# Conditioned sequence trunk with LRU, GLA and mLSTM branches and feed-forward

A Trainium2 kernel in Tile, and a series of changes to it. Each change is traced through the code, then its result is given.

The kernel normalises and modulates a 2048-wide input, runs three gated branches, merges them, and adds an output projection and a feed-forward network. `stream` loads weight groups on the SP queue, which `manual_schedule` keeps in written order, splits each into `hi` and `lo` on the Scalar and Vector engines, and accumulates three products per 128-row k tile in PSUM. Meanwhile `run` follows a step string: `L` loads one unit of conditioning weights into a borrowed raw tile, `C` advances a unit's F16 split, and `V` or `F` visits held units, multiplying them into the single `pa` bank. Raw tiles come from the id list in `slots` and share tags with activations, so a load waits until the tag's earlier tile has had its last access. `issue_after` adds same-engine ordering edges; apart from these and SP's order, ordering comes from data dependencies and tile slots.

## The inputs

The reference program's inputs, by name, type and shape:

~~~text
x_prompt: float32 [1, 256, 2048]
x_sample: float32 [8, 4, 2048]
c_prompt: float32 [1, 2048]
c_sample: float32 [8, 2048]
state_lru_h: float32 [1, 8, 1024]
state_lru_conv: float32 [1, 8, 3, 1024]
state_gla: float32 [1, 8, 4, 128, 256]
state_mlstm_C: float32 [1, 8, 4, 256, 256]
state_mlstm_n: float32 [1, 8, 4, 256]
state_mlstm_m: float32 [1, 8, 4]
state_mlstm_conv: float32 [1, 8, 3, 1024]
w_ada: float32 [1, 2048, 12288]
b_ada: float32 [1, 12288]
g_norm1: float32 [1, 2048]
g_norm2: float32 [1, 2048]
w_in: float32 [1, 2048, 12312]
lru_conv_w: float32 [1, 4, 1024]
lru_conv_b: float32 [1, 1024]
lru_w_a: float32 [1, 8, 128, 128]
lru_b_a: float32 [1, 1024]
lru_w_x: float32 [1, 8, 128, 128]
lru_b_x: float32 [1, 1024]
lru_lam: float32 [1, 1024]
gla_w_g2: float32 [1, 16, 512]
gla_b_g: float32 [1, 512]
gla_g_norm: float32 [1, 256]
ml_conv_w: float32 [1, 4, 1024]
ml_conv_b: float32 [1, 1024]
ml_w_q: float32 [1, 256, 4, 4]
ml_w_k: float32 [1, 256, 4, 4]
ml_w_v: float32 [1, 256, 4, 4]
ml_b_if: float32 [1, 8]
ml_g_norm: float32 [1, 256]
w_br_lru: float32 [1, 1024, 2048]
w_br_gla: float32 [1, 1024, 2048]
w_br_ml: float32 [1, 1024, 2048]
w_out: float32 [1, 2048, 2048]
w_ff1: float32 [1, 2048, 8192]
w_ff2: float32 [1, 8192, 2048]
g_final: float32 [2048]
~~~

## The kernel

This version passes the check below. Parts that the changes do not touch are left out, as marked.

~~~python
import math
from contextlib import ExitStack, nullcontext
import concourse.bass as bass
import concourse.tile as tile
from concourse import mybir
from concourse._compat import with_exitstack
F32 = mybir.dt.float32
F32R = mybir.dt.float32r
AF = mybir.ActivationFunctionType
ALU = mybir.AluOpType
AX = mybir.AxisListType
P = 128
D = 2048
KT = D // P
NP = 256
NB = 8
TS = 4
NS = NB * TS
N = NP + NS
EPS = 1e-6
BIG = 3.4028235e38
SH1, SC1, GT1, SH2, SC2, GT2 = range(6)
NPRE = 3
# ... lines 24 to 26 left out
CONSTS = [("ident", 128), ("eye", 32), ("bcol", 8), ("smask", 32), ("slo", 32),
          ("glo", 128), ("causal", 128), ("bdm", 128), ("hsel", 4), ("head", 4), ("half", 2)]
PARAMS = [("bada", 96), ("g1", 16), ("g2", 16), ("gf", 16),
# ... lines 30 to 38 left out
COFF, CW = _offsets(CONSTS)
POFF, PW = _offsets(PARAMS)
B_LRU, B_Q, B_GATE, B_MX, B_MO, B_MG = 0, 2, 6, 8, 10, 12
@with_exitstack
def trunk(ctx, tc, io):
    nc = tc.nc
    PSUM = bass.MemoryType.PSUM
    V, S, G, T, Q = nc.vector, nc.scalar, nc.gpsimd, nc.tensor, nc.sync
    cp = ctx.enter_context(tc.tile_pool(name="cp", bufs=1))
    big = ctx.enter_context(tc.tile_pool(name="big", bufs=1))
    wp = ctx.enter_context(tc.tile_pool(name="wp", bufs=3))
    sp = ctx.enter_context(tc.tile_pool(name="sp", bufs=2))
    pm = ctx.enter_context(tc.tile_pool(name="pm", bufs=4, space=PSUM))
    px = ctx.enter_context(tc.tile_pool(name="px", bufs=2, space=PSUM))
    pi = ctx.enter_context(tc.tile_pool(name="pi", bufs=1, space=PSUM))
    pa = ctx.enter_context(tc.tile_pool(name="pa", bufs=1, space=PSUM))
    ring = ctx.enter_context(tc.tile_pool(name="ring", bufs=1))
    ctx.enter_context(tc.manual_schedule(engines={mybir.EngineType.SP}))
    uid = [0]
    def nm(s):
        uid[0] += 1
        return f"{s}_{uid[0]}"
    def slot(i, dt=F32):
        return big.tile([P, 8, N], dt, tag=f"s{i}", name=nm(f"s{i}"))
    def flat(t):
        return t.rearrange("p a n -> p (a n)")
    def misc():
        return px.tile([P, 512], F32, tag="px", name=nm("px"))
    def longp():
        return pi.tile([P, 512], F32, tag="pi", name=nm("pi"))
    def sc(shape, tag, bufs=2):
        return sp.tile(shape, F32, tag=tag, name=nm(tag), bufs=bufs)
    con = cp.tile([P, CW], F32, tag="con", name="con")
    par = cp.tile([P, PW], F32, tag="par", name="par")
    first = 144
    G.dma_start(par[:, 0:first], io["par"][:, 0:first])
    def C(n):
        a, w = COFF[n]
        return con[:, a:a + w]
    def Pm(n):
        a, w = POFF[n]
        return par[:, a:a + w]
    ident, eye = C("ident"), C("eye")
    ones = cp.tile([P, P], F32, tag="ones", name="ones")
    V.memset(ones, 1.0)
    eps = cp.tile([P, 1], F32, tag="eps", name="eps")
    V.memset(eps, EPS)
    def row(n):
        return sp.tile([P, N], F32, tag=f"r_{n}", name=nm("row"), bufs=1)
    def t288(dt=F32):
        return sp.tile([P, N], dt, tag="t288", name=nm("t288"), bufs=5)
# ... lines 90 to 94 left out
    def head_bcast(p, r, w=N):
        def f(h):
            T.matmul(p[:, 0:w], ident[:, 32 * h:32 * h + 1].to_broadcast([P, P]), r[:, 0:w], start=True, stop=True)
        return f
    at = {"raw": (None,), "hi": (None,), "lo": (None,), "n": 0}
    bufs = {"raw": 3, "hi": 3, "lo": 3}
    def weight_tile(kind):
        i = at[kind][at["n"] % len(at[kind])]
        dt = F32 if kind == "raw" else F32R
        if i is None:
            return wp.tile([P, 1024], dt, tag=kind, name=nm(kind), bufs=bufs[kind])
        if i == "st":
            return sp.tile([P, 1028], dt, tag="st", name=nm("st"), bufs=2)[:, 0:1024]
        return flat(slot(i, dt))[:, 0:1024]
    def weight_tiles():
        at["n"] += 1
        return [weight_tile(n) for n in ("raw", "hi", "lo")]
    def stream(w, blk, act, kt, evac, g0=0, width=512, ahead=True, k0=0, kg=2, behind=None):
        nm_t = width // P
        pss = [pm.tile([P, 512], F32, tag="mm", name=nm("mm")) for _ in range(nm_t)]
        for g in range(k0 // kg, kt // kg):
            with tc.high_priority() if ahead else nullcontext():
                raw, hi, lo = (t.rearrange("p (k m) -> p k m", k=kg) for t in weight_tiles())
                Q.dma_start(raw, w[blk, g0 + g].rearrange("p (k m) -> p k m", k=kg))
                pace["hi"] = S.activation(hi, raw, AF.Copy)
                with tc.issue_after(behind.ins) if behind and g == 0 else nullcontext():
                    pace["lo"] = V.tensor_tensor(out=lo, in0=raw, in1=hi.bitcast(F32), op=ALU.subtract)
            def part(m, kk, i):
                k = kg * g + kk
                ps, ms = pss[m][:, :N], slice(m * P, (m + 1) * P)
                xh, xl = act(k)
                w, x = ((hi, xh), (hi, xl), (lo, xh))[i]
                pace["last"] = T.matmul(ps, w[:, kk, ms], x, start=k == k0 and i == 0, stop=k == kt - 1 and i == 2)
            if behind and g == 0:
                for i in range(3):
                    for kk in range(kg):
                        for m in range(nm_t):
                            with tc.issue_after(pace["last"].ins) if pace["last"] else nullcontext():
                                part(m, kk, i)
                yield
                continue
            if behind and g == 1:
                for m in range(nm_t):
                    for kk in range(kg):
                        for i in range(2):
                            with tc.issue_after(pace["last"].ins):
                                part(m, kk, i)
            for m in range(nm_t):
                for kk in range(kg):
                    for i in range(2 if behind and g == 1 else 0, 3):
                        part(m, kk, i)
                if g == kt // kg - 1:
                    with tc.high_priority():
                        evac(m, pss[m][:, :N])
            yield
    pace = {"every": (), "n": 0, "last": None}
    def every(p, skip=0):
        pace.update(every=p.split(), n=-skip)
    def run(gen):
        for _ in gen:
            if pace["every"]:
                if pace["n"] >= 0:
                    step(pace["every"][pace["n"] % len(pace["every"])])
                pace["n"] += 1
            for g in list(side):
                with tc.high_priority(), ExitStack() as behind:
                    for e in ("last", "lo", "hi", "prod"):
                        behind.enter_context(tc.issue_after(pace[e].ins))
                    if next(g, side) is side:
                        side.remove(g)
    side = []
    def beside(g):
        side.append(g)
        return g
    def finish(g):
        while g in side:
            if next(g, side) is side:
                side.remove(g)
    ct, th9 = (t288()[:, 0:KT * 9].rearrange("p (k c) -> p k c", k=KT) for _ in range(2))
# ... lines 174 to 176 left out
    silc = cp.tile([P, KT * 9 + 23], F32, tag="silc", name="silc")
    V.memset(silc[:, KT * 9:], 0.0)
    V.tensor_scalar(silc[:, 0:KT * 9].rearrange("p (k c) -> p k c", k=KT), th9, 0.5, None, ALU.mult)
    def words(a, i, dt):
        return a.bitcast(dt).rearrange("p (a two) -> p a two", two=2)[:, :, i]
    silp = cp.tile([P, KT * 32], BF16, tag="silp", name="silp")
    def silu_parts():
        o = silp.rearrange("p (k c) -> p k c", c=32)
        cols = KT * 9
        r, q = (t288()[:, 0:cols] for _ in range(2))
        G.memset(silp, 0.0)
        c3 = lambda a: a.rearrange("p (k c) -> p k c", k=KT)
        V.tensor_copy(o[:, :, 0:9], c3(words(silc[:, 0:cols], 1, BF16)))
        V.tensor_tensor(out=r, in0=silc[:, 0:cols], in1=words(silc[:, 0:cols], 1, BF16), op=ALU.subtract)
        V.tensor_copy(o[:, :, 9:18], c3(words(r, 1, BF16)))
        V.tensor_tensor(out=q, in0=r, in1=words(r, 1, BF16), op=ALU.subtract)
        V.tensor_copy(o[:, :, 18:27], c3(q))
    mod = cp.tile([P, 6, KT, 9], F32, tag="mod", name="mod")
    modf = mod.rearrange("p j k c -> p (j k c)")
    bada = Pm("bada").rearrange("p (j k) -> p j k", j=6)
    def by_feature(ps, h, n):
        t = t288()[:, 0:n]
        V.transpose(t, ps[:, 256 * h:256 * h + n])
        return t.rearrange("p (m c) -> p m c", c=32)
    slots = {"ids": (None,), "n": 1, "queue": Q}
    halves_of = {}
    def raw_tile():
        i = slots["ids"][slots["n"] % len(slots["ids"])]
        slots["n"] += 1
        if i is None:
            return [ring.tile([P, 2048], F32, tag="ag", name=nm("ag"))]
        if i in ("xh", "xl"):
            if i not in halves_of:
                halves_of[i] = flat(big.tile([P, KT, N], F32, tag=i, name=nm(i)))[:, 0:4096].rearrange("p (i m) -> p i m", i=2), [0, 1]
            t, turn = halves_of[i]
            turn.reverse()
            return [t[:, turn[0]]]
        if i == "st":
            return [sp.tile([P, 1028], F32, tag="st", name=nm("st"), bufs=2)[:, 0:1024] for _ in range(2)]
        return [flat(slot(i))[:, 0:2048]]
    def cond_product(name, load, each, cols, stat, finish):
        acc_ = []
        def products(raw, q):
            if not acc_:
                acc_.append(pa.tile([P, 512], F32, tag="pa", name=nm("pa")))
            ps = acc_[0]
            for i in range(each):
                k = each * q + i
                n = each // len(raw)
                views = [raw[i // n][:, cols * (i % n):cols * (i % n) + cols]] if n else raw
                w = cols // len(views)
                for h, v in enumerate(views):
                    v = v.rearrange("p (m j f) -> p j m f", j=4, f=32)
                    for j in range(4):
                        pace["prod"] = T.matmul(ps[32 * j:32 * j + 32, h * w // 4:(h + 1) * w // 4], stat(k), v[:, j],
                                                start=k == 0 and h == 0, stop=k == KT - 1, skip_group_check=True)
        def end():
            hs = range(-(-cols // 1024))
            with tc.high_priority():
                pvs = [by_feature(acc_[0], h, min(256, cols // 4 - 256 * h)) for h in hs]
            for h in hs:
                with tc.high_priority():
                    finish(h, pvs[h])
        n = KT // each
        for q in range(n):
            def ld(q=q):
                raw = raw_tile()
                load(raw, q)
                return raw
            yield name, ld, lambda raw, q=q: products(raw, q), end if q == n - 1 else None
    high = {"ids": (None,), "n": 0}
    def high_tile():
        i = high["ids"][high["n"] % len(high["ids"])]
        high["n"] += 1
        if i is None:
            return sp.tile([P, 2048], F16, tag="uh", name=nm("uh"), bufs=3)
        if "xl" not in high:
            high["xl"] = flat(big.tile([P, KT, N], F32, tag="xl", name=nm("xl")))[:, 0:4096].bitcast(F16)
        return high["xl"][:, 2048 * i:2048 * i + 2048]
    def cond_parts(name, load, each, finish):
        acc_ = []
        def parts(u, ks):
            e = [[sc([P, 1], "ue", 12) for _ in range(2)] for _ in u]
            for (w, h, c), (t, scale) in zip(u, e):
                S.activation(h, w, AF.Abs, accum_out=t)
                V.tensor_scalar(t.bitcast(I32), t.bitcast(I32), 0x7F800000, None, ALU.bitwise_and)
                V.tensor_scalar(t, t, 2.0 ** -86, 2.0 ** -14, ALU.max, ALU.mult)
                V.tensor_scalar(scale.bitcast(I32), t.bitcast(I32), -1, 254 << 23, ALU.mult, ALU.add)
                yield
            for (w, h, c), (t, scale), k in zip(u, e, ks):
                S.activation(h, w, AF.Copy, scale=scale)
                S.activation(c, silp[:, 32 * k:32 * k + 32], AF.Copy, scale=t)
                V.scalar_tensor_tensor(words(w, 0, F16), w, scale, h, ALU.mult, ALU.subtract)
                yield
        def products(u, q):
            if not acc_:
                acc_.append(pa.tile([P, 512], F32, tag="pa", name=nm("pa")))
            ps = acc_[0]
            for _ in u[1]:
                pass
            for i, (w, h, c) in enumerate(u[0]):
                a = 0 if each == 2 else 256 * i
                for n, v in enumerate((h, words(w, 0, F16))):
                    v = v.rearrange("p (m j f) -> p j m f", j=4, f=32)
                    for j in range(4):
                        pace["prod"] = T.matmul(ps[32 * j:32 * j + 32, a:a + 256], c, v[:, j], start=q == i == n == 0,
                                                stop=q == KT // each - 1 and n == 1, skip_group_check=True)
        def end():
            for h in range(3 - each):
                with tc.high_priority():
                    pv = by_feature(acc_[0], h, 256)
                    o = sc([P, 8, 9], "cor")
                    V.tensor_tensor(out=o, in0=pv[:, :, 9:18], in1=pv[:, :, 18:27], op=ALU.add)
                    V.tensor_tensor(out=pv[:, :, 0:9], in0=pv[:, :, 0:9], in1=o, op=ALU.add)
                    finish(h, pv)
        for q in range(KT // each):
            def ld(q=q):
                raw = raw_tile()
                load(raw, q)
                w = raw if len(raw) == 2 else [raw[0][:, 0:1024], raw[0][:, 1024:2048]]
                h = high_tile()
                u = [(w[i], h[:, 1024 * i:1024 * i + 1024], sp.tile([P, 32], BF16, tag="uc", name=nm("uc"), bufs=6)) for i in range(2)]
                return u, parts(u, [each * q + (i if each == 2 else 0) for i in range(2)])
            yield name, ld, lambda u, q=q: products(u, q), end if q == KT // each - 1 else None
    def ada_finish(kind, n=8):
        def finish(h, pv):
            r = slice(n * h, n * h + n)
            o = mod[:, kind, r, :]
            V.tensor_tensor(out=o, in0=pv[:, :, 0:9], in1=bada[:, kind, r].unsqueeze(2).to_broadcast([P, n, 9]), op=ALU.add)
            if kind in (SC1, SC2):
                gg = Pm("g1" if kind == SC1 else "g2")
                V.scalar_tensor_tensor(o, o, 1.0, gg[:, r].unsqueeze(2).to_broadcast([P, n, 9]), ALU.add, ALU.mult)
        return finish
    wada = {k: io["wada"][i] for i, k in enumerate((SH1, GT1, SH2, SC2, GT2))}
    def silu_c(k):
        return silc[:, 9 * k:9 * k + 32]
    def ada(kind):
        def load(raw, k):
            if len(raw) == 2:
                for h in range(2):
                    slots["queue"].dma_start(raw[h], wada[kind][h, k])
            else:
                slots["queue"].dma_start(raw[0].rearrange("p (h m) -> p h m", h=2), wada[kind][:, k].rearrange("h p m -> p h m"))
        return cond_product(kind, load, 1, 2048, silu_c, ada_finish(kind))
    def ada_half(name, kind, h, parts=False):
        def load(raw, q):
            for i, r in enumerate(raw):
                n = 2 // len(raw)
                a = 2 * q + n * i
                slots["queue"].dma_start(r.rearrange("p (k m) -> p k m", k=n), wada[kind][h, a:a + n].rearrange("k p m -> p k m"))
        if parts:
            return cond_parts(name, load, 2, lambda _, pv: ada_finish(kind)(h, pv))
        return cond_product(name, load, 2, 1024, silu_c, lambda _, pv: ada_finish(kind)(h, pv))
    def ada_quarter(name, h):
        def load(raw, q):
            n = 2048 // len(raw)
            for i, r in enumerate(raw):
                Q.dma_start(r, io["wsc"][h, q, :, n * i:n * i + n])
        return cond_product(name, load, 4, 512, silu_c, lambda _, pv: ada_finish(SC1, 4)(h, pv))
    def shift_product(dst, nb):
        def load(raw, k):
            slots["queue"].dma_start(raw[0][:, 0:512 * nb].rearrange("p (b m) -> p b m", b=nb),
                        io["win"][B_Q:B_Q + nb, k // 2, :, 512 * (k % 2):512 * (k % 2) + 512].rearrange("b p m -> p b m"))
        def add(h, o):
            n = o.shape[1]
            while h and shifts[0] in side:
                yield
            for m in range(n):
                d = dst[h][:, m, 0:NP]
                V.tensor_scalar(d, d, o[:, m, 0:1], None, ALU.add)
                yield
            d = smp(dst[h])[:, 0:n]
            G.tensor_tensor(out=d, in0=d, in1=o[:, :, 1:9].unsqueeze(3).to_broadcast([P, n, NB, TS]), op=ALU.add)
        def end(h, pv):
            o = sc([P, 8, 9], "cor")[:, 0:pv.shape[1]]
            V.tensor_copy(o, pv[:, :, 0:9])
            shifts.append(beside(add(h, o)))
        return cond_product("cor", load, 1, 512 * nb, lambda k: modf[:, (SH1 * KT + k) * 9:(SH1 * KT + k) * 9 + 32], end)
    done = set()
    held = []
    shifts = []
    def units():
        for h in range(4):
            yield from ada_quarter(f"sc{h}", h)
        yield from ada_half("sh0", SH1, 0)
        yield from ada_half("sh1", SH1, 1)
        yield from shift_product((qk, vv), NPRE)
        yield from ada(GT1)
        for h in range(2):
            yield from ada_half(f"sj{h}", SH2, h, h == 1)
        for h in range(2):
            yield from ada_half(f"sm{h}", SC2, h, h == 1)
        for h in range(2):
            yield from ada_half(f"gt{h}", GT2, h, h == 1)
    left = units()
    also = {}
    def load_one():
        u = next(left, None)
        if u:
            held.append((u[0], u[1](), u[2], u[3]))
    late = []
    def evaluate():
        while late:
            late.pop()()
    def visit(n=99):
        evaluate()
        for _ in range(min(n, len(held))):
            name, raw, products, end = held.pop(0)
            products(raw)
            if end:
                done.add(name)
                if name == "gt0":
                    late.append(end)
                else:
                    end()
    def step(cs):
        for c in cs:
            if c == "L":
                load_one()
            elif c == "E":
                evaluate()
            elif c == "C":
                with tc.issue_after(pace["hi"].ins), tc.issue_after(pace["lo"].ins):
                    next((0 for u in held if len(u[1]) == 2 and next(u[1][1], 1) is None), 0)
            elif c in "VF":
                with tc.high_priority(), tc.issue_after(pace["last"].ins):
                    visit(4 if c == "F" else 99)
            elif c in also:
                also[c]()
    def drain(n):
        while n not in done:
            if not held:
                load_one()
            names = [u[0] for u in held]
            visit(len(names) - names[::-1].index(n) if n in names else 99)
    def sumsq(ps, x, k, s):
        if k == 0:
            S.activation(s, x, AF.Square)
            return
        sq = t288()
        pace["sq"] = S.activation(sq, x, AF.Square)
        if k < KT - 3:
            G.tensor_tensor(out=s, in0=s, in1=sq, op=ALU.add)
            sq = s
        elif k == KT - 3:
            pair.append(sq)
        elif k == KT - 2:
            V.tensor_tensor(out=sq, in0=sq, in1=pair.pop(), op=ALU.add)
        if k in (KT - 4, KT - 2, KT - 1):
            pace["sum"] = T.matmul(ps[:, :N], ones, sq, start=k == KT - 4, stop=k == KT - 1)
    pair = []
    def sumsq_last(ps, x, k, s):
# ... lines 429 to 432 left out
        else:
            pair.append(sq)
        if k == KT - 1:
            with tc.issue_after(pace["last"].ins):
                for i, q in enumerate(pair):
                    T.matmul(ps[:, :N], ones, q, start=i == 0, stop=i == 4)
    def inv_sqrt(r, src, **ka):
        with tc.high_priority():
            t = t288()
            V.transpose(t, src)
# ... lines 443 to 447 left out
    def rstd_of(ps):
        return inv_sqrt(row("lf"), ps[:, :N], bias=eps, scale=1.0 / D)
    def smp(a):
        return a[..., NP:N].rearrange("p k (b t) -> p k b t", b=NB)
    def split(dst_h, dst_l, src):
        n = src.shape[1]
        step = 2 if len(src.shape) == 3 else n
        for a in range(0, n, step):
            r = slice(a, min(a + step, n))
            S.activation(dst_h[:, r], src[:, r], AF.Copy)
            V.tensor_tensor(out=dst_l[:, r], in0=src[:, r], in1=dst_h[:, r].bitcast(F32), op=ALU.subtract)
    def halves(a, b):
        return lambda k: a[:, k, :] if k < 8 else b[:, k - 8, :]
# ... lines 461 to 464 left out
    xh = big.tile([P, KT, N], F32R, tag="xh", name="xh1")
    xl = big.tile([P, KT, N], F32R, tag="xl", name="xl1")
    ps = longp()
    def act1(k):
        return xh[:, k, :], xl[:, k, :]
    win = io["win"]
    def to_slot(dst, base):
        def f(m, p):
            S.copy(dst[:, base + m, :], p)
        return f
    slots.update(ids=(2, 3, 4, 5, 6, 7, None, "st"), n=0)
    for u in range(4):
        load_one()
    for u in range(4):
        sq = t288()
        S.activation(sq, xin(u), AF.Square)
        with tc.issue_after(pace["prod"].ins) if u else nullcontext():
            pace["sum"] = T.matmul(ps[:, :N], ones, sq, start=u == 0, stop=False)
        with tc.issue_after(pace["sum"].ins):
            visit(1)
    qk, vv = slot(8), slot(9)
    def pair_of(k):
        t = (xa, xb)[k // 8]
        return t[:, k % 8:k % 8 + 2, :], slice(k, k + 2)
    def samples(x, r, kind, op, V=V):
        xs, h = x[:, :, NP:N], xh[:, r, NP:N]
        V.tensor_tensor(out=smp(x), in0=smp(x), in1=mod[:, kind, r, 1:9].unsqueeze(3).to_broadcast([P, 2, NB, TS]), op=op)
        V.tensor_copy(h, xs)
        return V.tensor_tensor(out=xl[:, r, NP:N], in0=xs, in1=h.bitcast(F32), op=ALU.subtract)
    def scale(k, order=None):
        def then(i):
            if order is not None:
                order[i.ins.engine] = i
            return i
        def now(e):
            return tc.issue_after(order[e].ins) if order and e in order else nullcontext()
        x, r = pair_of(k)
        A, W = mybir.EngineType.Activation, mybir.EngineType.DVE
        if order and W in order:
            samples(x, r, SC1, ALU.mult, G)
        else:
            then(samples(x, r, SC1, ALU.mult))
        for i in range(2):
            f = mod[:, SC1, k + i, 0:1]
            with now(A):
                then(S.activation(xh[:, k + i, 0:NP], x[:, i, 0:NP], AF.Copy, scale=f))
            with now(W):
                l = then(V.scalar_tensor_tensor(xl[:, k + i, 0:NP], x[:, i, 0:NP], f, xh[:, k + i, 0:NP].bitcast(F32), ALU.mult, ALU.subtract))
        return l
    def normalise(k):
        x, r = pair_of(k)
        for i in range(2):
            V.scalar_tensor_tensor(x[:, i, 0:NP], x[:, i, 0:NP], mod[:, SC1, k + i, 0:1], rs[:, 0:NP], ALU.mult, ALU.mult)
        V.tensor_tensor(out=x[:, :, NP:N], in0=x[:, :, NP:N], in1=rs[:, NP:N].unsqueeze(1).to_broadcast([P, 2, NS]), op=ALU.mult)
    def shift(k):
        x, r = pair_of(k)
        samples(x, r, SH1, ALU.add)
        for i in range(2):
            f = mod[:, SH1, k + i, 0:1]
            S.activation(xh[:, k + i, 0:NP], x[:, i, 0:NP], AF.Identity, bias=f)
            V.scalar_tensor_tensor(xl[:, k + i, 0:NP], x[:, i, 0:NP], f, xh[:, k + i, 0:NP].bitcast(F32), ALU.add, ALU.subtract)
    def add_slot(dst, base):
        def f(m, p):
            d = dst[:, base + m, :]
            V.tensor_tensor(out=d, in0=d, in1=p, op=ALU.add)
        return f
    def by_rstd(dst, base):
        d = dst[:, base:base + 4, :]
        V.tensor_tensor(out=d, in0=d, in1=rs.unsqueeze(1).to_broadcast([P, 4, N]), op=ALU.mult)
        yield
    def more_x():
        k = 4 * len(xs_) + 4
        xs_.append(Q.dma_start((xa, xb)[k // 8][:, k % 8:k % 8 + 4, :], io["x"][:, k:k + 4, :]))
    def norm_part():
        for k in range(2 * len(sums) + 4, 2 * len(sums) + 6):
            sq = ssq if k == 4 else t288()
            with tc.issue_after(pace["hi"].ins):
                S.activation(sq, xin(k), AF.Square)
            if k > 4:
                V.tensor_tensor(out=ssq, in0=ssq, in1=sq, op=ALU.add)
        sums.append(0)
    def next_scales():
        for h in range(1, 4):
            while f"sc{h}" not in done or len(sums) < 2 * h:
                yield
            for k in (4 * h, 4 * h + 2):
# ... lines 551 to 711 left out
    hselr = cp.tile([P, 4], F32R, tag="hselr", name="hselr")
# ... lines 713 to 716 left out
    for b in range(2):
        run(stream(win, B_LRU + b, act1, KT, to_slot(lx, 4 * b)))
        if b == 0:
            lru_ = beside(lru())
            wn = sp.tile([P, 1028], F32, tag="st", name=nm("st"), bufs=2)[:, 0:512].rearrange("p (k c) -> p k c", k=KT)
# ... lines 722 to 726 left out
    sm = cp.tile([P, N], F32, tag="sm", name="sm")
# ... lines 728 to 746 left out
    def softlog(dst, p, bias, tmp):
        S.activation(tmp, p, AF.Abs, bias=bias)
        V.tensor_scalar(dst, p, bias, 0.0, ALU.add, ALU.min)
    def by_sequence(qm, q):
        G.memset(qm, 0.0)
        G.tensor_copy(qm.rearrange("p n (b j) -> p n b j", b=NB)[:, :, :, 0:TS], q)
    def quarters(t):
        t = t.rearrange("p (h j i) -> p h j i", h=4, j=4)
        G.tensor_copy(t, ident.rearrange("p (h i) -> p h i", h=4).unsqueeze(2).to_broadcast([P, 4, 4, NS]))
        return t.rearrange("p h j i -> p h (j i)")
    def by_head(dst, src):
        dst = dst.rearrange("p (h i) -> p h i", h=4)
        V.tensor_tensor(out=dst, in0=src.unsqueeze(1).to_broadcast([P, 4, NS]), in1=C("head").unsqueeze(2).to_broadcast([P, 4, NS]), op=ALU.mult)
        return dst
    def parts(dst, src, rep, los):
        n, w = dst.shape[1:]
        p = misc()[:, 0:n * w].rearrange("p (h e) -> p h e", h=n)
        for h in range(n):
            for i in range(2):
                T.matmul(p[:, h], rep[:, h], src[i], start=i == 0, stop=i == 1)
        S.copy(dst, p)
        for a, b in los:
            V.tensor_tensor(out=dst[a:b], in0=p[a:b], in1=dst[a:b].bitcast(F32), op=ALU.subtract)
    def rounded(dst, src):
        S.activation(dst[0], src, AF.Copy)
        V.tensor_tensor(out=dst[1], in0=src, in1=dst[0].bitcast(F32), op=ALU.subtract)
        return dst
    K_LO, V_LO = ((32, 64), (96, 128)), ((64, 128),)
    def spread(vx, v, half):
        for b in range(4 * half, 4 * half + 4):
            S.activation(vx[:, b], v.bitcast(F32), AF.Copy, scale=C("bcol")[:, b:b + 1])
# ... lines 778 to 792 left out
    def row_parts(t, r):
        S.activation(t[:, 0], r, AF.Copy)
        V.tensor_tensor(out=t[:, 1], in0=r, in1=t[:, 0].bitcast(F32), op=ALU.subtract)
        return t[:, 0], t[:, 1]
# ... lines 797 to 809 left out
    def gla():
# ... lines 811 to 833 left out
        TAU = 1.0 / 16
# ... lines 835 to 906 left out
        for h in range(5):
            if h < 4:
                st = sp.tile([P, 1028], F32, tag="st", name=nm("st"), bufs=2)[:, 0:1024].rearrange("p (c e) -> p c e", c=4)
# ... lines 910 to 947 left out
        def first():
            parts(kp, k2, rep, K_LO)
            parts(vp[:, 0:2], v2, rep, V_LO)
        def second():
            parts(vp[:, 2:4], v2, rep[:, 2:4], V_LO)
        def load(n):
            tiles[n] = sp.tile([P, 1028], F32, tag="st", name=nm("st"), bufs=2)
            G.dma_start(tiles[n][:, 0:1024], io["gla"][n])
# ... lines 956 to 991 left out
        def do(s, f, *a):
            at.setdefault(s, []).append(lambda: f(*a))
# ... lines 994 to 999 left out
        def roots():
            inv_sqrt(rs, head_sums(sq), bias=eps, scale=1.0 / 256)
            rhl.extend(row_parts(slot(4, F32R), rs))
# ... lines 1003 to 1024 left out
    def merge(br, y, w):
        for b in range(4):
            if br == 0 and b == 2:
                visit()
                slots.update(ids=(None,), n=0)
                every("L . V . . .", skip=5)
            if br == 0:
                gt = acc[b // 2][:, 4 * (b % 2):4 * (b % 2) + 4, :]
            elif br == 1:
                gt = ring.tile([P, 2048], F32, tag="ag", name=nm("ag"))[:, 0:4 * N].rearrange("p (k n) -> p k n", k=4)
            else:
                gt = slot(4)[:, 0:4, :]
            run(stream(win, B_MG + 4 * br + b, act1, KT, lambda m, p: S.activation(gt[:, m, :], p, AF.Tanh, scale=0.5)))
            if br == 0 and b == 0:
                for g in (*shifts, lru_):
                    finish(g)
                gla_.append(beside(gla()))
            if br == 1 and b == 0:
                finish(gla_[0])
                slots.update(ids=("st",), n=0)
                silu_parts()
                every("L . V . L . V . . . L . . CC CC V" + 40 * " .")
            if br == 2 and b == 0:
                finish(ml_)
                mrg.extend([slot(0, F32R), slot(1, F32R), slot(2, F32R), slot(3, F32R)])
            def ev(m, p):
                k = 4 * b + m
                a = acc[k // 8][:, k % 8, :]
                if br == 0:
                    V.scalar_tensor_tensor(a, gt[:, m, :], 1.0, p, ALU.add, ALU.mult)
                    return
                t = t288()
                V.scalar_tensor_tensor(t, gt[:, m, :], 1.0, p, ALU.add, ALU.mult)
                (V if br == 1 else G).tensor_tensor(out=a, in0=a, in1=t, op=ALU.add)
                if br == 2:
                    h, l = mrg[k // 8][:, k % 8, :], mrg[2 + k // 8][:, k % 8, :]
                    S.activation(h, a, AF.Copy, scale=0.5)
                    V.scalar_tensor_tensor(l, a, 0.5, h.bitcast(F32), ALU.mult, ALU.subtract)
            run(stream(w, b, lambda k: (y[0][:, k, :], y[1][:, k, :]), 8, ev))
# ... lines 1064 to 1105 left out
        def bt(a):
            return a.rearrange("p (b t) -> p b t", b=NB)
# ... lines 1108 to 1143 left out
    def mlstm():
# ... lines 1145 to 1249 left out
        for h in range(4):
# ... lines 1251 to 1267 left out
            if h % 2 == 0:
                cst = sp.tile([P, 1028], F32, tag="st", name=nm("st"), bufs=2)
# ... lines 1270 to 1311 left out
        def part(dst, src, i, los):
            parts(dst[:, 2 * i:2 * i + 2], src, rep[:, 2 * i:2 * i + 2], los)
# ... lines 1314 to 1318 left out
        def load(n):
            i = n % 4
            tiles[n] = sp.tile([P, 1028], F32, tag="st", name=nm("st"), bufs=2) if i < 2 else s9[:, 1028 * (i - 2):1028 * (i - 1)]
            G.dma_start(tiles[n], io["mC"][n])
# ... lines 1323 to 1326 left out
        def inter(n):
# ... lines 1328 to 1341 left out
            if q == 3:
                pos[h] = sc([P, 257], "os", 1)
                S.copy(pos[h], po[:, 0:257])
        def update(n):
            h, q = n // 4, n % 4
            s4 = tiles[n].rearrange("p (b d e) -> p b d e", b=2, d=2)
            for i in range(2):
                b = 2 * q + i
                pu = misc().rearrange("p (d e) -> p d e", d=2)
                for d in range(2):
                    T.matmul(pu[:, d], kp[:, h, d * P:(d + 1) * P], vxs[h][:, b, :], start=True, stop=True)
                for d in range(2):
                    s = s4[:, i, d, 0:256]
                    V.scalar_tensor_tensor(s, s, csb[:, h, b:b + 1], pu[:, d], ALU.mult, ALU.add)
                s = s4[:, i, :, 256]
                V.scalar_tensor_tensor(s, s, csb[:, h, b:b + 1], pnb[:, h, :, b], ALU.mult, ALU.add)
        def store(n):
            S.dma_start(io["o_C_s"][n], tiles[n])
# ... lines 1360 to 1371 left out
        def do(s, f, *a):
            at.setdefault(s, []).append(lambda: f(*a))
        def pair(k):
            return 5 + 3 * k
# ... lines 1376 to 1386 left out
        for k in range(8):
# ... lines 1388 to 1390 left out
            for i in range(2):
                n = 2 * k + i
                do(s + i, update, n)
                do(s + i + 1, store, n)
                do(s + i - 3, load, n)
# ... lines 1396 to 1398 left out
        def last():
            S.activation(den, den, AF.Abs)
            V.tensor_tensor(out=den, in0=den, in1=xr, op=ALU.max)
            V.scalar_tensor_tensor(den, den, EPS, den, ALU.mult, ALU.mult)
        def roots():
            r = row("gc")
            V.scalar_tensor_tensor(r, head_sums(sq), 1.0 / 256, den, ALU.mult, ALU.add)
            rs.extend(row_parts(slot(2, F32R), inv_sqrt(r, r)))
        do(e + 3, last)
        do(e + 4, roots)
        yield from steps(at)
        while not mos:
            yield
        mo = mos[0]
        y = slot(8, F32R), slot(9, F32R)
        for h in range(4):
# ... lines 1415 to 1417 left out
            yield
        yml.extend(y)
    mos = []
    ml_ = beside(mlstm())
    merge(1, ygla, io["wbg"])
    slots.update(ids=(None,), n=0, queue=Q)
    every("L . . CC CC V" + 12 * " .", skip=10)
    mo = slot(3)
    for b in range(2):
        def ev_mo(m, p, b=b):
            S.activation(mo[:, 4 * b + m, :], p, AF.Tanh, scale=0.5)
        run(stream(win, B_MO + b, act1, KT, ev_mo))
    mos.append(mo)
    visit()
    slots.update(ids=(None, "st", 5), n=0)
    every("L L . L CC CC CC CC CC CC . V . . . L L L CC CC CC CC CC CC V" + 3 * " . . . L L L V", skip=4)
    merge(2, yml, io["wbm"])
    visit()
    slots.update(ids=("xh", "xh", 8, 9, None, "st", 6, 7, "xh", "xh", 8, 9, "xl", "xl", None, "st"), n=0)
    high.update(ids=(None, None, None, 0, 1, 2, 3, None), n=0)
    every("L L . L CC LCC CC LCC CC LCC CC LCC F LCC CC LCC CC LCC CC LCC CC LF . . L L . L L . . ." + 20 * " .")
    x2 = (slot(4), slot(5))
    for i in range(4):
        S.dma_start(x2[i // 2][:, 4 * (i % 2):4 * (i % 2) + 4, :], io["x"][:, 4 * i:4 * i + 4, :])
    pss = longp()
    ssum = row("gc")
    def act_m(k):
        return mrg[k // 8][:, k % 8, :], mrg[2 + k // 8][:, k % 8, :]
    def resid(x, z, kind, k):
        V.scalar_tensor_tensor(x[:, 0:NP], z[:, 0:NP], mod[:, kind, k, 0:1], x[:, 0:NP], ALU.mult, ALU.add)
        t = sc([P, NS], "rs_t", 2)
        bc = [P, NB, TS]
        V.tensor_tensor(out=t.rearrange("p (b t) -> p b t", b=NB), in0=z[:, NP:N].rearrange("p (b t) -> p b t", b=NB),
                        in1=mod[:, kind, k, 1:9].unsqueeze(2).to_broadcast(bc), op=ALU.mult)
        V.tensor_tensor(out=x[:, NP:N], in0=x[:, NP:N], in1=t, op=ALU.add)
    xf = []
    def scaled(b):
        x, f = (t[b // 2][:, 4 * (b % 2):4 * (b % 2) + 4, :] for t in (x2, xf))
        for i in range(4):
            G.tensor_scalar(f[:, i, 0:NP], x[:, i, 0:NP], mod[:, SC2, 4 * b + i, 0:1], None, ALU.mult)
        G.tensor_tensor(out=smp(f), in0=smp(x), in1=mod[:, SC2, 4 * b:4 * b + 4, 1:9].unsqueeze(3).to_broadcast([P, 4, NB, TS]), op=ALU.mult)
    for b in range(4):
        def ev_o(m, p, b=b):
            k = 4 * b + m
            x = x2[k // 8][:, k % 8, :]
            resid(x, p, GT1, k)
            if k == KT - 1:
                with tc.high_priority(), tc.issue_after(pace["last"].ins):
                    visit(4)
                with tc.issue_after(pace["prod"].ins):
                    sumsq(pss, x, k, ssum)
                with tc.high_priority(), tc.issue_after(pace["sum"].ins):
                    visit()
            else:
                sumsq(pss, x, k, ssum)
            if k == KT - 4:
                S.activation(sc([P, 1], "warm", 1), ssum[:, 0:1], AF.Sqrt)
        if b == 3:
            drain("sm1")
            xf.extend((slot(6), slot(7)))
            for i in range(3):
                scaled(i)
        run(stream(io["wout"], b, act_m, KT, ev_o))
    every("")
    scaled(3)
    rs = rstd_of(pss)
    xh2 = big.tile([P, KT, N], F32R, tag="xh", name="xh2")
    xl2 = big.tile([P, KT, N], F32R, tag="xl", name="xl2")
    with tc.high_priority():
        for k in range(KT):
            f = row(("ar", "mr")[k % 2])
            E = V if k < 2 else G
            h, l, sh = xh2[:, k, :], xl2[:, k, :], mod[:, SH2, k, 0:1]
            V.tensor_tensor(out=f, in0=xf[k // 8][:, k % 8, :], in1=rs, op=ALU.mult)
            S.activation(h[:, 0:NP], f[:, 0:NP], AF.Identity, bias=sh)
            fs = f[:, NP:N].rearrange("p (b t) -> p b t", b=NB)
# ... lines 1494 to 1499 left out
    def ff1(hb):
        hh, hl = slot(hb % 2, F32R), slot(2 + hb % 2, F32R)
        for b in range(2):
            def ev(m, p, b=b):
                r = t288()
                S.activation(r, p, AF.Relu)
                G.tensor_tensor(out=r, in0=r, in1=r, op=ALU.mult)
                i = 4 * b + m
                split(hh[:, i, :], hl[:, i, :], r)
            run(stream(io["wf1"], 2 * hb + b, ahead=hb + b > 0, act=lambda k: (xh2[:, k, :], xl2[:, k, :]), kt=KT, evac=ev))
        return hh, hl
# ... lines 1511 to 1523 left out
                    return
                resid(x, p, GT2, k)
                sumsq_last(pss, x, k, ssum)
                if k < KT - 4:
                    S.activation(x, x, AF.Copy, scale=Pm("gf")[:, k:k + 1])
            run(stream(io["wf2"], b, lambda k: (h[0][:, k, :], h[1][:, k, :]), 8, ev, g0=4 * hb))
    h = ff1(0)
    at.update(raw=(None, None, 8))
    slots.update(ids=(9, None, "st"), n=0)
    high.update(ids=(None,))
    every("E L . L . L . . C C C C C C C C C C C C V . .")
    for hb in range(8):
        hn = ff1(hb + 1) if hb < 7 else None
        if hb == 6:
            drain("gt1")
        if hb == 7:
            pss = longp()
            ssum = row("gc")
        ff2(hb, h)
        h = hn
    with tc.issue_after(pace["sq"].ins):
        for k in range(12, 14):
            x = x2[1][:, k - 8, :]
            S.activation(x, x, AF.Copy, scale=Pm("gf")[:, k:k + 1])
    rs = rstd_of(pss)
    for i, (a, b) in enumerate(((0, 1), (1, 3), (3, 6), (6, 8), (8, 11), (11, 14), (14, 16))):
        t = x2[a // 8][:, a % 8:(b - 1) % 8 + 1, :]
        with tc.high_priority():
            if b <= 14:
                V.tensor_tensor(out=t, in0=t, in1=rs.unsqueeze(1).to_broadcast([P, b - a, N]), op=ALU.mult)
# ... lines 1554 to 1558 left out
OUTS = {"o_y": (P, KT, N), "o_lh": (P, 8, 9), "o_lconv": (P, 8, 27), "o_mconv": (P, 8, 27), "o_gla_p": (P, 4, 256),
        "o_gla_s": (8, P, 1024), "o_C_p": (2, P, 1028), "o_C_s": (16, P, 1028), "o_m": (P, 9)}
def _consts():
# ... lines 1562 to 1566 left out
    c["bcol"] = (p[:, None] % 32) // TS == np.arange(NB)[None]
    sm = ((p[:, None] % 32) // TS == i[None] // TS) & (p[:, None] % TS <= i[None] % TS)
    c["smask"] = sm
    c["ident"] = p[:, None] == p[None]
    c["eye"] = p[:, None] % 32 == i[None]
    c["slo"] = np.where(sm, -BIG, 0.0)
    gm = (p[:, None] // 64 == p[None] // 64) & (p[:, None] <= p[None])
    c["glo"] = np.where(gm, -BIG, 0.0)
# ... lines 1575 to 1580 left out
def kernel(**inputs):
# ... lines 1582 to 1584 left out
    I = {k: np.asarray(v) for k, v in inputs.items()}
# ... lines 1586 to 1590 left out
    def fm(v):
        v = v.reshape(v.shape[:-1] + (-1, P))
        return np.moveaxis(np.moveaxis(v, -1, 0), -1, 1)
    def flat(v):
        return v.reshape(v.shape[0], -1)
    wi = I["w_in"][0]
# ... lines 1597 to 1599 left out
    def rows(v):
        return np.repeat(np.moveaxis(v, -1, 0), 32, 0).reshape(P, -1)
# ... lines 1602 to 1616 left out
    arrays = {
        "lst": np.ascontiguousarray(flat(fm(I["state_lru_conv"][0]))), "mst": np.ascontiguousarray(flat(fm(I["state_mlstm_conv"][0]))),
        "wg2": np.tile(np.pad(I["gla_w_g2"][0], ((8, 8), (0, 0))), (4, 1)),
# ... lines 1620 to 1630 left out
    for n, a in arrays.items():
        io[n] = nc.dram_tensor(n, a.shape, F32, kind="ExternalInput").ap()
    for n, s in OUTS.items():
        io[n] = nc.dram_tensor(n, s, F32, kind="ExternalOutput").ap()
# ... lines 1635 to 1639 left out
    def convs(o):
        o = o.transpose(2, 1, 0).reshape(27, 1024)
        return o[0:3].reshape(1, 1, 3, 1024), o[3:].reshape(1, NB, 3, 1024)
# ... lines 1643 to 1654 left out
~~~

## The check

Each version is built for the chip and then run in the instruction-level simulator with its race detector on. The run must end, and the outputs must be finite and agree with the reference within bounds. A version can fail by a data race (a PSUM bank conflict among them), a semaphore race, a deadlock, NaN or inf, wrong values, a read of memory that it has not written, or a refusal by the build. The simulator fills memory that was never written with NaN and refuses most reads of bytes that still belong to an earlier tile. Tile gives a tile its slot at its first write; tiles of one tag take their slots in the order in which the code first writes them, while other ready work may be reordered; a deadlock over slots is found when the kernel is built.

## Change 1, to the kernel above

~~~diff
--- before.py
+++ after.py
@@ -191,6 +191,7 @@
         V.tensor_copy(o[:, :, 9:18], c3(words(r, 1, BF16)))
         V.tensor_tensor(out=q, in0=r, in1=words(r, 1, BF16), op=ALU.subtract)
         V.tensor_copy(o[:, :, 18:27], c3(q))
+        V.tensor_scalar(silp, silp, 2.0 ** -14, None, ALU.mult)
     mod = cp.tile([P, 6, KT, 9], F32, tag="mod", name="mod")
     modf = mod.rearrange("p j k c -> p (j k c)")
     bada = Pm("bada").rearrange("p (j k) -> p j k", j=6)
@@ -244,15 +245,6 @@
                 load(raw, q)
                 return raw
             yield name, ld, lambda raw, q=q: products(raw, q), end if q == n - 1 else None
-    high = {"ids": (None,), "n": 0}
-    def high_tile():
-        i = high["ids"][high["n"] % len(high["ids"])]
-        high["n"] += 1
-        if i is None:
-            return sp.tile([P, 2048], F16, tag="uh", name=nm("uh"), bufs=3)
-        if "xl" not in high:
-            high["xl"] = flat(big.tile([P, KT, N], F32, tag="xl", name=nm("xl")))[:, 0:4096].bitcast(F16)
-        return high["xl"][:, 2048 * i:2048 * i + 2048]
     def cond_parts(name, load, each, finish):
         acc_ = []
         def parts(u, ks):
@@ -260,8 +252,8 @@
             for (w, h, c), (t, scale) in zip(u, e):
                 S.activation(h, w, AF.Abs, accum_out=t)
                 V.tensor_scalar(t.bitcast(I32), t.bitcast(I32), 0x7F800000, None, ALU.bitwise_and)
-                V.tensor_scalar(t, t, 2.0 ** -86, 2.0 ** -14, ALU.max, ALU.mult)
-                V.tensor_scalar(scale.bitcast(I32), t.bitcast(I32), -1, 254 << 23, ALU.mult, ALU.add)
+                V.tensor_scalar(t, t, 2.0 ** -100, None, ALU.max)
+                V.tensor_scalar(scale.bitcast(I32), t.bitcast(I32), -1, 268 << 23, ALU.mult, ALU.add)
                 yield
             for (w, h, c), (t, scale), k in zip(u, e, ks):
                 S.activation(h, w, AF.Copy, scale=scale)
@@ -294,7 +286,7 @@
                 raw = raw_tile()
                 load(raw, q)
                 w = raw if len(raw) == 2 else [raw[0][:, 0:1024], raw[0][:, 1024:2048]]
-                h = high_tile()
+                h = sp.tile([P, 2048], F16, tag="uh", name=nm("uh"), bufs=3)
                 u = [(w[i], h[:, 1024 * i:1024 * i + 1024], sp.tile([P, 32], BF16, tag="uc", name=nm("uc"), bufs=6)) for i in range(2)]
                 return u, parts(u, [each * q + (i if each == 2 else 0) for i in range(2)])
             yield name, ld, lambda u, q=q: products(u, q), end if q == KT // each - 1 else None
@@ -364,8 +356,7 @@
         yield from ada(GT1)
         for h in range(2):
             yield from ada_half(f"sj{h}", SH2, h, h == 1)
-        for h in range(2):
-            yield from ada_half(f"sm{h}", SC2, h, h == 1)
+        yield from ada(SC2)
         for h in range(2):
             yield from ada_half(f"gt{h}", GT2, h, h == 1)
     left = units()
@@ -407,8 +398,7 @@
         while n not in done:
             if not held:
                 load_one()
-            names = [u[0] for u in held]
-            visit(len(names) - names[::-1].index(n) if n in names else 99)
+            visit()
     def sumsq(ps, x, k, s):
         if k == 0:
             S.activation(s, x, AF.Square)
@@ -1430,12 +1420,11 @@
     mos.append(mo)
     visit()
     slots.update(ids=(None, "st", 5), n=0)
-    every("L L . L CC CC CC CC CC CC . V . . . L L L CC CC CC CC CC CC V" + 3 * " . . . L L L V", skip=4)
+    every("L L . . L CC CC CC CC CC CC V . . . L L L CC CC CC CC CC CC V" + 3 * " . . . L L L V", skip=4)
     merge(2, yml, io["wbm"])
     visit()
-    slots.update(ids=("xh", "xh", 8, 9, None, "st", 6, 7, "xh", "xh", 8, 9, "xl", "xl", None, "st"), n=0)
-    high.update(ids=(None, None, None, 0, 1, 2, 3, None), n=0)
-    every("L L . L CC LCC CC LCC CC LCC CC LCC F LCC CC LCC CC LCC CC LCC CC LF . . L L . L L . . ." + 20 * " .")
+    slots.update(ids=("xh", "xh", 8, 9, None, "st", "xl", "xl", 8, 9, None, "st", "xh", "xh", "xl", "xl"), n=0)
+    every("L L L L L L L L . V . . ." + " L L ." * 4 + 20 * " .", skip=3)
     x2 = (slot(4), slot(5))
     for i in range(4):
         S.dma_start(x2[i // 2][:, 4 * (i % 2):4 * (i % 2) + 4, :], io["x"][:, 4 * i:4 * i + 4, :])
@@ -1450,7 +1439,7 @@
         V.tensor_tensor(out=t.rearrange("p (b t) -> p b t", b=NB), in0=z[:, NP:N].rearrange("p (b t) -> p b t", b=NB),
                         in1=mod[:, kind, k, 1:9].unsqueeze(2).to_broadcast(bc), op=ALU.mult)
         V.tensor_tensor(out=x[:, NP:N], in0=x[:, NP:N], in1=t, op=ALU.add)
-    xf = []
+    xf = (slot(6), slot(7))
     def scaled(b):
         x, f = (t[b // 2][:, 4 * (b % 2):4 * (b % 2) + 4, :] for t in (x2, xf))
         for i in range(4):
@@ -1473,8 +1462,7 @@
             if k == KT - 4:
                 S.activation(sc([P, 1], "warm", 1), ssum[:, 0:1], AF.Sqrt)
         if b == 3:
-            drain("sm1")
-            xf.extend((slot(6), slot(7)))
+            drain(SC2)
             for i in range(3):
                 scaled(i)
         run(stream(io["wout"], b, act_m, KT, ev_o))
@@ -1530,7 +1518,6 @@
     h = ff1(0)
     at.update(raw=(None, None, 8))
     slots.update(ids=(9, None, "st"), n=0)
-    high.update(ids=(None,))
     every("E L . L . L . . C C C C C C C C C C C C V . .")
     for hb in range(8):
         hn = ff1(hb + 1) if hb < 7 else None
~~~

The change moves the 2^-14 factor from the per-tile scaling into `silp`, drops `high_tile`, computes `SC2` as one full `ada` product, and reorders `slots` ids and `every` patterns around it. Two things are to be checked: whether `scale`, `h` and `c` stay in range and their factors cancel with `268 << 23`, and whether every raw tile in the new ids list can be freed before its load's turn on the SP queue.

After the mask, `t` is the power of two 2^E at or below the row's sum of |w|, raised to at least 2^-100, so its exponent field e lies between 27 and 254. `268 << 23` minus those bits has field 268 - e, between 14 and 241, so `scale` is 2^14/t. The Trainium skill's page "VectorE: DVE Perf Modes" puts this arithmetic in FP32; every value is a small multiple of 2^23, hence exact. |w| is below 2^(E+1), so |h| is below 2^15, inside F16. `c` carries 2^-14 and t in BF16, which `words` reads as the upper half of an FP32 word and so has FP32's exponent range, and the factors multiply to 1.

The third merge loads `SC2`'s first eight units. The other eight load at `wout` trips 3 to 10 into xh, xh, 8, 9, `ag`, `st`, xl, xl, whose older readers (`act1`, the merge's `y`, the units of `visit()`) are written earlier. `V` at trip 12 visits all eight before `gt0` reuses that storage from trip 16. `drain(SC2)` then finds its name in `done`, and no raw tile of the new list takes slots 6 and 7, which serve `xf`. Each load waits on work whose own SP loads precede it.

Verdict: it passes the check.

Result: the version passed the check.

## Change 2, to the kernel above

~~~diff
--- before.py
+++ after.py
@@ -1430,7 +1430,7 @@
     mos.append(mo)
     visit()
     slots.update(ids=(None, "st", 5), n=0)
-    every("L L . L CC CC CC CC CC CC . V . . . L L L CC CC CC CC CC CC V" + 3 * " . . . L L L V", skip=4)
+    every("L L . . L CC CC CC CC CC CC V . . . L L L CC CC CC CC CC CC V" + 3 * " . . . L L L V", skip=4)
     merge(2, yml, io["wbm"])
     visit()
     slots.update(ids=("xh", "xh", 8, 9, None, "st", 6, 7, "xh", "xh", 8, 9, "xl", "xl", None, "st"), n=0)
@@ -1530,7 +1530,6 @@
     h = ff1(0)
     at.update(raw=(None, None, 8))
     slots.update(ids=(9, None, "st"), n=0)
-    high.update(ids=(None,))
     every("E L . L . L . . C C C C C C C C C C C C V . .")
     for hb in range(8):
         hn = ff1(hb + 1) if hb < 7 else None
~~~

The change shifts the third load and the six `CC` steps after it in the third merge's pattern one place later, and removes `high.update(ids=(None,))` before the feed-forward loop. Two things are to be checked: whether the slot 5 load, at its new place in SP's order, waits on nothing issued later, and whether every tile `high_tile` returns to the `gt1` units still owns its bytes beside `xl2`.

With `skip=4`, step s runs in trip s + 4, so the third `L`, step 4, runs in trip 8. The gate stream fills trips 0 to 7, and `finish(ml_)` follows it, so mlstm's accesses are written before the slot 5 load and their SP loads stand ahead of it. Twelve `C` still serve three units of four yields. This place holds.

`high` keeps `(None, None, None, 0, 1, 2, 3, None)` with `n` at 8 after `sm1`'s eight units. `gt1` draws three `uh` tiles, then index 0 at its fourth unit. "xl" is already in `high`, so the tile made for `sm1` comes back, and its last access moves into the feed-forward loop.

Tag `xl` has one slot. Before `xl2` is written, `gt0`'s fifth unit takes id "xl", and `raw_tile` makes a new `xl` tile. Its `dma_start` in `ada_half` waits for the slot. The slot waits for `gt1`'s accesses, these wait for `gt1`'s raw loads, and SP holds those loads behind the waiting `gt0` load. The circle is closed.

Verdict: it deadlocks.

Result: the version deadlocked.

~~~text
DeadlockException: Deadlock detected!
Tile xl_1669_12162 (needed by I-12163, InstDMACopy from kernel.py::326) is waiting for a slot of tag 'xl' of pool 'big' (bufs=1); all of that tag's slots are held by xl_1525_11185.
If the tiles on a line above must be live at the same time, raise bufs= for their tag or give some of them another tag.
  line 1634, in kernel: with tile.TileContext(nc, schedule_with_timeline_sim=True) as tc:
~~~

## Change 3, on top of change 1

~~~diff
--- before.py
+++ after.py
@@ -365,30 +365,17 @@
         u = next(left, None)
         if u:
             held.append((u[0], u[1](), u[2], u[3]))
-    late = []
-    def evaluate():
-        while late:
-            late.pop()()
     def visit(n=99):
-        evaluate()
         for _ in range(min(n, len(held))):
             name, raw, products, end = held.pop(0)
             products(raw)
             if end:
+                end()
                 done.add(name)
-                if name == "gt0":
-                    late.append(end)
-                else:
-                    end()
     def step(cs):
         for c in cs:
             if c == "L":
                 load_one()
-            elif c == "E":
-                evaluate()
-            elif c == "C":
-                with tc.issue_after(pace["hi"].ins), tc.issue_after(pace["lo"].ins):
-                    next((0 for u in held if len(u[1]) == 2 and next(u[1][1], 1) is None), 0)
             elif c in "VF":
                 with tc.high_priority(), tc.issue_after(pace["last"].ins):
                     visit(4 if c == "F" else 99)
@@ -476,7 +463,7 @@
     def pair_of(k):
         t = (xa, xb)[k // 8]
         return t[:, k % 8:k % 8 + 2, :], slice(k, k + 2)
-    def samples(x, r, kind, op, V=V):
+    def samples(x, r, kind, op):
         xs, h = x[:, :, NP:N], xh[:, r, NP:N]
         V.tensor_tensor(out=smp(x), in0=smp(x), in1=mod[:, kind, r, 1:9].unsqueeze(3).to_broadcast([P, 2, NB, TS]), op=op)
         V.tensor_copy(h, xs)
@@ -490,9 +477,7 @@
             return tc.issue_after(order[e].ins) if order and e in order else nullcontext()
         x, r = pair_of(k)
         A, W = mybir.EngineType.Activation, mybir.EngineType.DVE
-        if order and W in order:
-            samples(x, r, SC1, ALU.mult, G)
-        else:
+        with now(W):
             then(samples(x, r, SC1, ALU.mult))
         for i in range(2):
             f = mod[:, SC1, k + i, 0:1]
~~~

The change removes `late`, `evaluate` and the `E` and `C` steps, runs every `end` inside `visit`, and puts all of `samples` on the Vector engine under `now(W)`. Two things are to be checked: whether each unit's `parts` work is complete before `products` reads `h` and `c`, and whether the `issue_after` edges around `samples` in `scale` form no cycle with its data dependencies.

With their branches gone, the letters `C` and `E` left in the strings advance nothing in `step`. `products` in `cond_parts` runs `for _ in u[1]:` ahead of its matmuls, which drives all four yields of `parts`: two for `t` and `scale`, two for `h`, `c` and the low halves. The matmuls are written after those writes and depend on them. Three held units need three `uh`, six `uc` and twelve `ue` tiles, exactly their bufs. `gt0`'s `end` now follows its eighth unit's matmuls in `ev_o`, so the transposes read a complete `pa`, and its one slot is free for `gt1`.

`samples` writes three Vector instructions in data order: the product into `x[:, :, NP:N]`, the copy into `xh`, the subtraction into `xl`. `then` stores only instructions already written, so every edge from `now(W)` leads from earlier to later code. The Scalar activations read columns `0:NP`, disjoint from these. Data dependencies lead forward in the code as well, so edges and dependencies together form no cycle.

Verdict: it passes the check.

Result: the version passed the check.

## Change 4, to the kernel above

~~~diff
--- before.py
+++ after.py
@@ -407,8 +407,7 @@
         while n not in done:
             if not held:
                 load_one()
-            names = [u[0] for u in held]
-            visit(len(names) - names[::-1].index(n) if n in names else 99)
+            visit()
     def sumsq(ps, x, k, s):
         if k == 0:
             S.activation(s, x, AF.Square)
@@ -486,7 +485,7 @@
     def pair_of(k):
         t = (xa, xb)[k // 8]
         return t[:, k % 8:k % 8 + 2, :], slice(k, k + 2)
-    def samples(x, r, kind, op, V=V):
+    def samples(x, r, kind, op):
         xs, h = x[:, :, NP:N], xh[:, r, NP:N]
         V.tensor_tensor(out=smp(x), in0=smp(x), in1=mod[:, kind, r, 1:9].unsqueeze(3).to_broadcast([P, 2, NB, TS]), op=op)
         V.tensor_copy(h, xs)
@@ -500,9 +499,7 @@
             return tc.issue_after(order[e].ins) if order and e in order else nullcontext()
         x, r = pair_of(k)
         A, W = mybir.EngineType.Activation, mybir.EngineType.DVE
-        if order and W in order:
-            samples(x, r, SC1, ALU.mult, G)
-        else:
+        with now(W):
             then(samples(x, r, SC1, ALU.mult))
         for i in range(2):
             f = mod[:, SC1, k + i, 0:1]
~~~

The change makes `drain` visit every held unit instead of stopping at the last one of the wanted name, and runs `samples` on the Vector engine under `now(W)`. Two things are to be checked: whether `gt0` units visited early by `drain("sm1")` keep their raw tiles and `pa` accumulation intact, and whether the `issue_after` edges around `samples` agree with the order its operands require.

In the `wout` string, steps 0 to 11 hold seven `L`, and step 13 holds the eighth; these are `sm1`'s eight units. `F` at step 12 visits four of them and `LF` at step 21 the other four, so `end` runs and "sm1" enters `done`. `drain("sm1")` stands before block 3, after trips 0 to 23, and its loop is not entered. The four `gt0` units then held keep their raw tiles, and `pa` receives `gt0` only in `ev_o` at the last k, four units and then four. At `drain("gt1")` only the last name of `units()` can be held, so the old count and 99 pop the same units. A `drain` elsewhere would still pop units in `units()` order, each after its own load, so `pa` accumulates as before.

`samples` now writes three Vector instructions: `x[:, :, NP:N]` is scaled, copied to `xh`, and subtracted into `xl`. `then` records instructions already written, so each `now(W)` edge leads forward in the code, as does each operand's dependency. The activation between pairs reads columns `0:NP` and needs none of the sample columns. No edge opposes an operand.

Verdict: it passes the check.

Result: the version passed the check.
